# A change to a kernel

A Trainium2 kernel in Tile. Each change is traced through the code before it is run; then its result is given, and at the end why.

## The inputs

From the reference program:

~~~python
D_MODEL = 2048
BATCH = 1
SEQ = 256
DEPTH = 1
MLA_HEADS = 8
MLA_Q_RANK = 512
MLA_KV_RANK = 512
MLA_NOPE = 128
MLA_ROPE = 64
MLA_V = 128
ROPE_THETA = 10000.0
FOX_HEADS = 8
FOX_HEAD_DIM = 128
MIX_WIDTH = MLA_HEADS * MLA_V + FOX_HEADS * FOX_HEAD_DIM
Q_BLOCK = 128
OFF_CQ = 0
OFF_CKV = OFF_CQ + MLA_Q_RANK
OFF_KR = OFF_CKV + MLA_KV_RANK
OFF_FQ = OFF_KR + MLA_ROPE
OFF_FK = OFF_FQ + FOX_HEADS * FOX_HEAD_DIM
OFF_FV = OFF_FK + FOX_HEADS * FOX_HEAD_DIM
OFF_FF = OFF_FV + FOX_HEADS * FOX_HEAD_DIM
IN_WIDTH = OFF_FF + FOX_HEADS
PEER_HEADS = 8
PEER_NKEYS = 128
PEER_EXPERTS = PEER_NKEYS * PEER_NKEYS
PEER_KEY_DIM = 128
PEER_TOPK = 16
PEER_TOKEN_BLOCK = 128
PLE_DIM = 256
ALPHA = (2 * DEPTH) ** 0.25
BETA = (8 * DEPTH) ** -0.25
NORM_EPS = 1e-6
NEG_INF = -1e30
kernel_name = "hybrid_mla_fox_peer_deepnorm"
_drawn_inputs = setup_inputs
def setup_inputs(seed: int = 0) -> dict:
    key = jax.random.key(seed)
    ks = jax.random.split(key, 24)
    f32 = jnp.float32
    def nrm(k, shape, scale):
        return jax.random.normal(k, shape, f32) * scale
    L = DEPTH
    return {
        "x": nrm(ks[0], (BATCH, SEQ, D_MODEL), 1.0),
        "p": nrm(ks[1], (DEPTH, BATCH, SEQ, PLE_DIM), 1.0),
        "positions": jnp.broadcast_to(jnp.arange(SEQ, dtype=jnp.int32)[None, :], (BATCH, SEQ)),
        "w_in": nrm(ks[2], (L, D_MODEL, IN_WIDTH), D_MODEL ** -0.5),
        "b_forget": 1.0 + nrm(ks[3], (L, FOX_HEADS), 0.5),
        "g_q_norm": 1.0 + nrm(ks[4], (L, MLA_Q_RANK), 0.02),
        "w_uq": nrm(ks[5], (L, MLA_Q_RANK, MLA_HEADS * (MLA_NOPE + MLA_ROPE)), MLA_Q_RANK ** -0.5),
        "g_kv_norm": 1.0 + nrm(ks[6], (L, MLA_KV_RANK), 0.02),
        "w_ukv": nrm(ks[7], (L, MLA_KV_RANK, MLA_HEADS * (MLA_NOPE + MLA_V)), MLA_KV_RANK ** -0.5),
        "w_out": nrm(ks[8], (L, MIX_WIDTH, D_MODEL), BETA * MIX_WIDTH ** -0.5),
        "ln1_g": 1.0 + nrm(ks[9], (L, D_MODEL), 0.02),
        "ln1_b": nrm(ks[10], (L, D_MODEL), 0.02),
        "peer_wq": nrm(ks[11], (L, D_MODEL, PEER_HEADS * PEER_KEY_DIM), D_MODEL ** -0.5),
        "peer_keys1": nrm(ks[12], (L, PEER_HEADS, PEER_NKEYS, PEER_KEY_DIM // 2), (PEER_KEY_DIM // 2) ** -0.5),
        "peer_keys2": nrm(ks[13], (L, PEER_HEADS, PEER_NKEYS, PEER_KEY_DIM // 2), (PEER_KEY_DIM // 2) ** -0.5),
        "peer_u": nrm(ks[14], (L, PEER_EXPERTS, D_MODEL), D_MODEL ** -0.5),
        "peer_v": nrm(ks[15], (L, PEER_EXPERTS, D_MODEL), BETA * PEER_HEADS ** -0.5),
        "ple_wgate": nrm(ks[16], (L, D_MODEL, D_MODEL), D_MODEL ** -0.5),
        "ple_wproj": nrm(ks[17], (L, PLE_DIM, D_MODEL), BETA * PLE_DIM ** -0.5),
        "ln2_g": 1.0 + nrm(ks[18], (L, D_MODEL), 0.02),
        "ln2_b": nrm(ks[19], (L, D_MODEL), 0.02),
    }
def setup_inputs(seed=0):
    import zlib
    import numpy as np
    out = dict(_drawn_inputs(seed))
    spreads = {}
    factors = {'g_q_norm': 8.0, 'g_kv_norm': 8.0, 'ln2_g': 2.848, 'ln2_b': 2.912}
    for name, (base, spread) in spreads.items():
        noise = np.random.default_rng([zlib.crc32(name.encode()), seed]).standard_normal(out[name].shape)
        drawn = base * np.exp(spread * noise) if base else spread * noise
        out[name] = __import__('jax').numpy.asarray(drawn.astype(out[name].dtype))
    for name, factor in factors.items():
        out[name] = (out[name] * factor).astype(out[name].dtype)
    return out
~~~

## The kernel

This version passes the check below. Parts that the changes do not touch are left out, as marked.

~~~python
from contextlib import ExitStack
import numpy as np
import concourse.bass as bass
import concourse.tile as tile
from concourse import mybir
from concourse._compat import with_exitstack
F32 = mybir.dt.float32
F32R = mybir.dt.float32r
BF16 = mybir.dt.bfloat16
I32 = mybir.dt.int32
U32 = mybir.dt.uint32
AF = mybir.ActivationFunctionType
OP = mybir.AluOpType
AX = mybir.AxisListType
P = 128
T = 256
D = 2048
KT = D // P
NH = 8
NK = 128
TOPK = 16
ALPHA = 2.0 ** 0.25
EPS = 1e-6
NEG = -1e30
C = 4
NCH = NK // C
# ... lines 27 to 36 left out
def block_kernel(ctx: ExitStack, tc: tile.TileContext, xT, xn, cst, pos, wz, wkf, wfv, wuq, wuk, wuv, wo, wq, wg, wp,
                 pT, keysT, lnrows, ut, vt, out):
    nc = tc.nc
    V, S, G, PE = nc.vector, nc.scalar, nc.gpsimd, nc.tensor
    keep = ctx.enter_context(tc.tile_pool(name="keep", bufs=1))
    stream = ctx.enter_context(tc.tile_pool(name="stream", bufs=1))
    psum = ctx.enter_context(tc.tile_pool(name="psum", bufs=1, space=bass.MemoryType.PSUM))
    dram = ctx.enter_context(tc.tile_pool(name="dram", bufs=1, space=bass.MemoryType.DRAM))
    def bank(tag, name):
        return psum.tile([P, 512], F32, name=name, tag=tag, bufs={"A": 4, "B": 2, "C": 2}[tag])
    def load(src, w=2048):
        r = stream.tile([P, w], F32, name="raw", tag="raw", bufs=3)
        nc.sync.dma_start(r, src)
        return r
    def split(src, lo_eng=None, w=1024):
        hi = stream.tile([P, w], F32R, name="hi", tag="hi", bufs=5)
        lo = stream.tile([P, w], F32R, name="lo", tag="lo", bufs=5)
        S.copy(hi, src)
        (lo_eng or V).tensor_tensor(lo, src, hi.bitcast(F32), op=OP.subtract)
        return hi, lo
    def pieces(src, lo_eng=None):
        r = load(src)
        for i in range(2):
            yield split(r[:, i * 1024:(i + 1) * 1024], lo_eng[i] if isinstance(lo_eng, tuple) else lo_eng)
    def b8(name, shape, dt=F32):
        return keep.tile(shape, dt, name=name, tag="b8", bufs=4)
# ... lines 63 to 70 left out
    acc = keep.tile([P, 2, D], F32, name="acc")
    NHL = [keep.tile([P, KT, 2, T], F32R, name="hl", tag="hl")]
    ph1 = ctx.enter_context(ExitStack())
    p1 = ph1.enter_context(tc.tile_pool(name="p1", bufs=1))
    xhl = NHL[0]
    kfr = stream.tile([P, KT * 72], F32, name="kfr", tag="raw", bufs=3)
    kfw = []
    for g in range(2):
        r = stream.tile([P, 2048], F32, name="raw", tag="raw", bufs=3)
        for q in range(2):
            c = slice((2 * g + q) * 288, (2 * g + q + 1) * 288)
            nc.sync.dma_start(kfr[:, c], wkf[:, c])
            nc.sync.dma_start(r[:, q * 1024:(q + 1) * 1024], xT[g][:, q * 1024:(q + 1) * 1024])
            kfw.append(split(kfr[:, c], w=288))
            rv = r[:, q * 1024:(q + 1) * 1024].rearrange("p (k t) -> p k t", t=T)
            ks = slice(g * 8 + q * 4, g * 8 + q * 4 + 4)
            S.copy(xhl[:, ks, 0], rv)
            V.tensor_tensor(xhl[:, ks, 1], rv, xhl[:, ks, 0].bitcast(F32), op=OP.subtract)
    nc.scalar.dma_start(cs, cst)
    def mm3(ps, whi, wlo, mov, first, last):
        PE.matmul(ps, whi, mov, start=first, stop=False)
        PE.matmul(ps[:, :T], wlo, mov[:, 0], start=False, stop=last)
    def fold(dst, ps, m=P, name="fold"):
        t = stream.tile([P, T], F32, name=name, tag="fold", bufs=4)
        S.copy(t[:m], ps[:m, T:])
        V.tensor_tensor(dst, ps[:m, :T], t[:m], op=OP.add)
    def zblock(src, dst, mov, lo_eng=None):
        ps = bank("A", "zps")
        k = 0
        for hi, lo in pieces(src, lo_eng):
            for j in range(8):
                c = slice(j * P, (j + 1) * P)
                mm3(ps, hi[:, c], lo[:, c], mov[:, k], k == 0, k == KT - 1)
                k += 1
        fold(dst, ps)
    def natural(psl, sts, hi, lo, first, last, n=512):
        nk = len(sts)
        for t in range(2):
            ts = slice(t * P, (t + 1) * P)
            for j in range(nk):
                c = slice(j * n, (j + 1) * n)
                st = sts[j]
                PE.matmul(psl[t], st[:, 0, ts], hi[:, c], start=first and j == 0, stop=False)
                PE.matmul(psl[t], st[:, 0, ts], lo[:, c], start=False, stop=False)
                PE.matmul(psl[t], st[:, 1, ts], hi[:, c], start=False, stop=last and j == nk - 1)
    def head_tile(name):
        return p1.tile([P, T], F32, name=name, tag="heads", bufs=17)
    kf = p1.tile([P, T], F32, name="kf")
    kps = bank("A", "zps")
    for g in range(4):
        hi, lo = kfw[g]
        for j in range(4):
            c = slice(j * 72, (j + 1) * 72)
            k = g * 4 + j
            PE.matmul(kps[:72], hi[:, c], xhl[:, k], start=k == 0, stop=False)
            PE.matmul(kps[:72, :T], lo[:, c], xhl[:, k, 0], start=False, stop=k == KT - 1)
    V.tensor_copy(identb, ident)
    V.tensor_copy(maskb, cc("mask"))
    fold(kf[:72], kps, 72)
    posi = p1.tile([P, T], I32, name="posi", tag="heads", bufs=17)
    nc.scalar.dma_start(posi, bass.AP(tensor=pos.tensor, offset=pos.offset, ap=[[0, P], [1, T]]))
# ... lines 132 to 136 left out
    V.tensor_scalar(ang, ang, cc("freq"), None, op0=OP.mult)
    MAGIC = 12582912.0
    V.tensor_scalar(rt[0], ang, float(1.0 / (2 * np.pi)), MAGIC, op0=OP.mult, op1=OP.add)
    V.tensor_scalar(rt[0], rt[0], MAGIC, None, op0=OP.subtract)
    c1 = 6.28125
    c2 = float(np.float32(np.round((2 * np.pi - c1) * 2 ** 20) / 2 ** 20))
    c3 = float(np.float32(2 * np.pi - c1 - c2))
    for c_ in (c1, c2, c3):
        V.scalar_tensor_tensor(ang, rt[0], -c_, ang, op0=OP.mult, op1=OP.add)
    PI = 3.1415925
    V.tensor_scalar(ang, ang, PI, -PI, op0=OP.min, op1=OP.max)
    S.activation(sinT, ang, AF.Sin)
    S.activation(rt[1], ang, AF.Sin, scale=0.5)
    V.tensor_tensor(rt[1], rt[1], rt[1], op=OP.mult)
    V.tensor_scalar(cosT, rt[1], -2.0, 1.0, op0=OP.mult, op1=OP.add)
    V.tensor_scalar(sinT, sinT, cc("sign"), None, op0=OP.mult)
    def rope(dst, lhs_plain, lhs_swap, src):
        a = bank("C", "rp")
        if lhs_plain is not None:
            PE.matmul(a[:, :T], lhs_plain, src, start=True, stop=True)
        PE.matmul(a[:, T:], lhs_swap, src, start=True, stop=True)
        t = head_tile("rtmp")
        V.tensor_tensor(t, a[:, T:], sinT, op=OP.mult)
        V.tensor_tensor(dst, src if lhs_plain is None else a[:, :T], cosT, op=OP.mult)
        V.tensor_tensor(dst, dst, t, op=OP.add)
# ... lines 162 to 166 left out
    V.tensor_scalar(f[0], kf[F0:F1], cc("bf", F0, F1), None, op0=OP.add)
    V.tensor_scalar(f[1], f[0], -1.0, None, op0=OP.mult)
    V.tensor_tensor(f[1], f[0], f[1], op=OP.min)
    S.activation(f[2], f[1], AF.Exp)
    V.tensor_scalar(f[1], f[2], 1.0, None, op0=OP.add)
    S.activation(f[2], f[1], AF.Ln)
    V.scalar_tensor_tensor(f[1], f[0], 0.0, f[2], op0=OP.min, op1=OP.subtract)
    V.tensor_tensor_scan(f[3], f[1], f[1], 0.0, op0=OP.add, op1=OP.bypass)
    fscale = P ** -0.5
    V.tensor_scalar(f[2], f[3], -1.0 / fscale, None, op0=OP.mult)
    negF = f[2]
    Fq = p1.tile([P, 2, NH], F32, name="Fq")
    fps = bank("C", "fps")
    for t in range(2):
        PE.transpose(fps[:, t * NH:(t + 1) * NH], f[3][:, t * P:(t + 1) * P], ident[F0:F1, F0:F1])
    V.tensor_copy(Fq, fps[:, :2 * NH].rearrange("p (t h) -> p t h", t=2))
    def values(srcs, sts_of):
        v = b8("vals", [P, 2, NH * P])
        for c, plist in enumerate(srcs):
            psl = [bank("A", "nat") for _ in range(2)]
            n = 2 * len(plist)
            i = 0
            for src in plist:
                for hi, lo in pieces(src):
                    natural(psl, sts_of(i), hi, lo, i == 0, i == n - 1)
                    i += 1
            for t in range(2):
                S.copy(v[:, t, c * 512:(c + 1) * 512], psl[t])
# ... lines 195 to 197 left out
    def compressed(blk0, gname):
        hl = b8("chl_" + gname, [P, 4, 2, T], F32R)
        z = [head_tile("cz") for _ in range(4)]
        ms = bank("C", "ms")
        for i in range(4):
            zblock(wz[blk0 + i], z[i], xhl)
            sq = head_tile("sq")
            S.activation(sq, z[i], AF.Square)
            PE.matmul(ms[:, :T], cc("mean"), sq, start=i == 0, stop=i == 3)
        rs = head_tile("rs")
        V.tensor_scalar(rs, ms[:, :T], EPS, None, op0=OP.add)
        S.activation(rs, rs, AF.Sqrt)
        V.reciprocal(rs, rs)
        for i in range(4):
            V.scalar_tensor_tensor(z[i], z[i], cc(gname)[:, i:i + 1], rs, op0=OP.mult, op1=OP.mult)
            S.copy(hl[:, i, 0], z[i])
            V.tensor_tensor(hl[:, i, 1], z[i], hl[:, i, 0].bitcast(F32), op=OP.subtract)
# ... lines 215 to 217 left out
    def attend(h, qT, kT, extra, scale, fcol, v):
        sps = bank("B", "sps")
        pr = p1.tile([P, 384], F32, name="pr", bufs=2)
        st = p1.tile([P, 2, 4], F32, name="st", bufs=2)
        for qb, (c0, n) in enumerate(((0, 128), (128, 256))):
            o = sps[:, c0:c0 + n]
            PE.matmul(o, qT[:, qb * P:(qb + 1) * P], kT[:, :n], start=True, stop=False)
            l, r = extra(qb, n)
            PE.matmul(o, l, r, start=False, stop=False)
            PE.matmul(sps[:, c0 + n - P:c0 + n], identb, maskb, start=False, stop=True)
            m, b, sm = (st[:, qb, i:i + 1] for i in range(3))
            V.reduce_max(m, o, axis=AX.X)
            if fcol is None:
                V.tensor_scalar(b, m, -scale, None, op0=OP.mult)
            else:
                fq_ = fcol[:, qb, h:h + 1]
                V.scalar_tensor_tensor(m, m, scale, fq_, op0=OP.mult, op1=OP.add)
                V.tensor_tensor(b, fq_, m, op=OP.subtract)
            S.activation(pr[:, c0:c0 + n], o, AF.Exp, bias=b, scale=scale, accum_out=sm)
            V.reciprocal(sm, sm)
            V.tensor_scalar(pr[:, c0:c0 + n], pr[:, c0:c0 + n], sm, None, op0=OP.mult)
        tps = bank("C", "tps")
        for i in range(3):
            PE.transpose(tps[:, i * P:(i + 1) * P], pr[:, i * P:(i + 1) * P], ident)
        pt = p1.tile([P, 384], F32, name="pt", bufs=2)
        S.copy(pt, tps[:, :384])
        po = bank("C", "po")
        PE.matmul(po[:, :T], v[:, 0, h * P:(h + 1) * P], pt[:, 0:256], start=True, stop=False)
        PE.matmul(po[:, P:T], v[:, 1, h * P:(h + 1) * P], pt[:, 256:384], start=False, stop=True)
        o = p1.tile([P, 2, T], F32R, name="oT", bufs=12)
        S.copy(o[:, 0], po[:, :T])
        V.tensor_tensor(o[:, 1], po[:, :T], o[:, 0].bitcast(F32), op=OP.subtract)
        return o
    o_fox = []
    for h in range(NH):
        q_, k_ = head_tile("fq"), head_tile("fk")
        zblock(wz[8 + 2 * h], q_, xhl)
        zblock(wz[9 + 2 * h], k_, xhl)
        o_fox.append(attend(
            h, q_, k_, lambda qb, n, h=h: (ident[F0:F1, F0 + h:F0 + h + 1].to_broadcast([8, P]), negF[:, :n]),
            fscale, Fq, fv))
    for t in range(2):
        nc.sync.dma_start(acc[:, t], xn[:, t])
    def up_blocks(srcs, mov, dsts):
        i = 0
        for src in srcs:
            for hi, lo in pieces(src):
                for b in range(2):
                    ps = bank("A", "zps")
                    for k in range(4):
                        c = slice((b * 4 + k) * P, (b * 4 + k + 1) * P)
                        mm3(ps, hi[:, c], lo[:, c], mov[:, k], k == 0, k == 3)
                    fold(dsts[i], ps)
                    i += 1
    qr_raw = [head_tile("qr") for _ in range(4)]
    up_blocks([wuq[2]], cq, qr_raw)
    qr = []
    for i in range(4):
        d_ = head_tile("qrr")
        rope(d_, None, cc("swap"), qr_raw[i])
        qr.append(d_)
    vm = values([[wuv[c]] for c in range(2)], lambda i: [ckv[:, 2 * i + j] for j in range(2)])
    mscale = 192.0 ** -0.5
    def wout_part(c, ktg0, heads, first):
        psl = [bank("A", "nat") for _ in range(2)]
        i = 0
        for g in range(2):
            for hi, lo in pieces(wo[c * 4 + ktg0 + g]):
                natural(psl, [heads[2 * i + j] for j in range(2)], hi, lo, i == 0, i == 3)
                i += 1
        for t in range(2):
            a = acc[:, t, c * 512:(c + 1) * 512]
            if first:
                V.scalar_tensor_tensor(a, a, ALPHA, psl[t], op0=OP.mult, op1=OP.add)
            else:
                V.tensor_tensor(a, a, psl[t], op=OP.add)
    o_mla = []
    for hg in range(2):
        qn = [head_tile("qn") for _ in range(4)]
        kn = [head_tile("kn") for _ in range(4)]
        up_blocks([wuq[hg]], cq, qn)
        up_blocks([wuk[hg]], ckv, kn)
        for j in range(4):
            h = hg * 4 + j
            r0 = 64 * (h % 2)
            o_mla.append(attend(
                h, qn[j], kn[j],
                lambda qb, n, h=h, r0=r0: (qr[h // 2][r0:r0 + 64, qb * P:(qb + 1) * P], kr[r0:r0 + 64, :n]),
                mscale, None, vm))
        for c in (2 * hg, 2 * hg + 1):
            wout_part(c, 2, o_fox, True)
    st1 = keep.tile([P, 2, 4, 6], F32, name="st1")
    for c in range(4):
# ... lines 311 to 330 stand in the diff
        return p2.tile(shape, dt, name=name, tag="tk", bufs=4)
    def c2(name, shape, dt=F32):
        return p2.tile(shape, dt, name=name, tag="c2", bufs=8)
    def c4(name, shape, dt=F32):
        return p2.tile(shape, dt, name=name, tag="c4", bufs=2)
    def ln_stats(stt, t, name):
        mv = keep.tile([P, 2], F32, name=name + "mv", bufs=2)
        V.bn_aggr(mv, stt[:, t])
        V.tensor_scalar(mv[:, 1:2], mv[:, 1:2], EPS, None, op0=OP.add)
# ... lines 340 to 352 stand in the diff
        ht = stream.tile([P, T], F32, name="ht", tag="fold", bufs=4)
# ... lines 354 to 380 stand in the diff
        V.match_replace(tmp, vals[:, 0:8], src, -3e38)
        V.max(vals[:, 8:16], tmp)
        V.max_index(idx[:, 8:16], vals[:, 8:16], tmp)
    tops = []
    for t in range(2):
        tv = p2.tile([P, 2, 3 * P], F32, name="tv", tag="tv", bufs=2)
        tops.append((tv[:, 0, :2 * P].rearrange("p (h i k) -> p h i k", h=NH, i=2),
                     tv[:, 1, :2 * P].bitcast(U32).rearrange("p (h i k) -> p h i k", h=NH, i=2),
                     tv[:, 0, 2 * P:].rearrange("p (h k) -> p h k", h=NH),
                     tv[:, 1, 2 * P:].bitcast(U32).rearrange("p (h k) -> p h k", h=NH)))
    def topk(t, h):
        hv, hi_, cv, ci = tops[t]
        tmp, cand = tk("ttmp", [P, 2 * P]), tk("cand", [P, 256])
        for i in range(2):
            top16(hv[:, h, i], hi_[:, h, i], sc[t][:, h, i * P:(i + 1) * P], tmp[:, i * P:(i + 1) * P])
        V.tensor_tensor(cand.rearrange("p (a b) -> p a b", a=TOPK),
# ... lines 397 to 459 stand in the diff
        cf = tk("cf", [P, 2, NH, TOPK])
        V.tensor_copy(hf, hi_)
# ... lines 462 to 536 stand in the diff
                                        ap=[[NK * TG, P], [P * NK * TG, T // TG], [1, C * TG]]))
        return gb
    def gated(c, j, gb):
        ga = gel.pop(c * C + j)
        gv = ga.rearrange("p (g t) -> p g t", t=TG)
        V.tensor_tensor(gv, gv, gb[:, :, j], op=OP.mult)
        at = c2("act", [P, 2, T], F32R)
        S.copy(at[:, 0], ga)
        V.tensor_tensor(at[:, 1], ga, at[:, 0].bitcast(F32), op=OP.subtract)
        acts[c, j] = at
    st2 = keep.tile([P, 2, 4, 6], F32, name="st2")
# ... lines 548 to 554 stand in the diff
        for t in range(2):
            ts = slice(t * P, (t + 1) * P)
            for q in range(2):
                cs_ = slice(q * 512, (q + 1) * 512)
                PE.matmul(ps[t][q], at[:, 0, ts], hi[:, cs_], start=j == 0, stop=False)
                PE.matmul(ps[t][q], at[:, 0, ts], lo[:, cs_], start=False, stop=False)
            for q in range(2):
                cs_ = slice(q * 512, (q + 1) * 512)
                PE.matmul(ps[t][q], at[:, 1, ts], hi[:, cs_], start=False, stop=j == C - 1)
        if j == C - 1:
            for t in range(2):
                for q in range(2):
                    a = acc[:, t, half * 1024 + q * 512:half * 1024 + (q + 1) * 512]
                    V.tensor_tensor(a, a, ps[t][q], op=OP.add)
    def vlast(half):
        c = NCH - 1
        vs = []
        for pr in range(2):
            vs += list(pieces(vt[c * 2 + half][:, pr * 2048:(pr + 1) * 2048]))
        for t in range(2):
            ts = slice(t * P, (t + 1) * P)
            ps = [bank("AABB"[2 * half + t], "vps") for q in range(2)]
            for j in range(C):
                hi, lo = vs[j]
                at = acts[c, j]
                for w, m, q in ((0, hi, 0), (0, hi, 1), (0, lo, 0), (0, lo, 1), (1, hi, 0), (1, hi, 1)):
                    PE.matmul(ps[q], at[:, w, ts], m[:, q * 512:(q + 1) * 512], start=j == 0 and w == 0 and m is hi,
                              stop=j == C - 1 and w == 1)
            for q in range(2):
                a = acc[:, t, half * 1024 + q * 512:half * 1024 + (q + 1) * 512]
                V.tensor_tensor(a, a, ps[q], op=OP.add)
                V.bn_stats(st2[:, t, 2 * half + q], a)
# ... lines 587 to 593 stand in the diff
    for c in range(NCH):
        if c + 1 < NCH:
            gb = gload(c + 1)
        for j in range(C):
            if nu < NK:
                ublock(nu)
                nu += 1
            if c + 1 < NCH:
                gated(c + 1, j, gb)
            if c + 1 < NCH:
                vpair(c, j // 2, j % 2)
    for half in range(2):
        vlast(half)
    r2 = [b8("r2", [P, D]) for _ in range(2)]
    for i in range(2):
        nc.scalar.dma_start(r2[i], bass.AP(tensor=lnrows.tensor, offset=lnrows.offset + (2 + i) * D,
                                           ap=[[0, P], [1, D]]))
    for t in range(2):
        mv = ln_stats(st2, t, "b")
        for c in range(4):
            cs_ = slice(c * 512, (c + 1) * 512)
            a = acc[:, t, cs_]
            V.scalar_tensor_tensor(a, a, mv[:, 0:1], r2[0][:, cs_], op0=OP.subtract, op1=OP.mult)
            V.scalar_tensor_tensor(a, a, mv[:, 1:2], r2[1][:, cs_], op0=OP.mult, op1=OP.add)
            if c % 2:
                cs2 = slice((c - 1) * 512, (c + 1) * 512)
                nc.sync.dma_start(out[t * P:(t + 1) * P, cs2], acc[:, t, cs2])
def _constants():
    c = np.zeros((P, CW), np.float32)
    i = np.arange(P)
    def put(name, a):
        c[:, CC[name][0]:CC[name][1]] = a
    put("ident", np.eye(P))
    sw = (i // 64) * 64 + (i % 64 + 32) % 64
# ... lines 628 to 644 left out
def _layout(x, p, positions, w_in, b_forget, g_q_norm, w_uq, g_kv_norm, w_ukv, w_out, ln1_g, ln1_b, peer_wq,
            peer_keys1, peer_keys2, peer_u, peer_v, ple_wgate, ple_wproj, ln2_g, ln2_b):
    A = np.ascontiguousarray
    def kmajor(w):
        k, n = w.shape
        return A(w.reshape(k // P, P, n).transpose(1, 0, 2)).reshape(P, -1)
    def chunked(w, g):
        k, n = w.shape
        a = w.reshape(k // (P * g), g, P, n // 512, 512).transpose(3, 0, 2, 1, 4)
        return A(a).reshape(-1, P, g * 512)
    x, w_in, w_uq, w_ukv, w_out = x[0], w_in[0], w_uq[0], w_ukv[0], w_out[0]
    d = {}
    xt = kmajor(A(x.T)).reshape(P, 2, 8 * T)
    d["xT"] = A(xt.transpose(1, 0, 2))
    d["xn"] = A(x.reshape(2, P, D).transpose(1, 0, 2))
    cst = _constants()
    def put(name, a):
        cst[:, CC[name][0]:CC[name][1]] = a
    put("gq", g_q_norm[0].reshape(4, P).T)
    put("gkv", g_kv_norm[0].reshape(4, P).T)
    put("l1g", ln1_g[0].reshape(KT, P).T)
    put("l1b", ln1_b[0].reshape(KT, P).T)
    cst[64:72, CC["bf"][0]] = b_forget[0]
    d["cst"] = cst
    d["pos"] = A(positions)
    cols = [OFF_CQ + i * P for i in range(4)] + [OFF_CKV + i * P for i in range(4)]
    for h in range(NH):
        cols += [OFF_FQ + h * P, OFF_FK + h * P]
    d["wz"] = np.stack([kmajor(w_in[:, c:c + P]) for c in cols])
    d["wkf"] = kmajor(np.concatenate([w_in[:, OFF_KR:OFF_FQ], w_in[:, OFF_FF:IN_W]], 1))
    d["wfv"] = chunked(w_in[:, OFF_FV:OFF_FF], 4)
    uq = w_uq.reshape(512, NH, 192)
    nope = [kmajor(uq[:, h, :128]) for h in range(NH)]
    rp = [kmajor(uq[:, 2 * i:2 * i + 2, 128:].reshape(512, 128)) for i in range(4)]
    d["wuq"] = np.stack([np.concatenate(s, 1) for s in (nope[:4], nope[4:], rp)])
    ukv = w_ukv.reshape(512, NH, 256)
    kn = [kmajor(ukv[:, h, :128]) for h in range(NH)]
    d["wuk"] = np.stack([np.concatenate(s, 1) for s in (kn[:4], kn[4:])])
    d["wuv"] = chunked(A(ukv[:, :, 128:]).reshape(512, 1024), 4)
# ... lines 684 to 690 stand in the diff
    d["lnrows"] = np.concatenate([ln1_g[0], ln1_b[0], ln2_g[0], ln2_b[0]])
    u = peer_u[0].reshape(NK, NK, KT, P)
    d["ut"] = A(u.transpose(1, 3, 2, 0)).reshape(NK, P, KT * NK)
    v = peer_v[0].reshape(NK, NCH, C, 2, 1024)
    d["vt"] = A(v.transpose(1, 3, 0, 2, 4)).reshape(NCH * 2, P, C * 1024)
    return d
_ORDER = ["xT", "xn", "cst", "pos", "wz", "wkf", "wfv", "wuq", "wuk", "wuv", "wo", "wq", "wg", "wp", "pT", "keysT",
          "lnrows", "ut", "vt"]
def kernel(**inputs):
    import concourse.bacc as bacc
    from concourse.bass_utils import run_bass_kernel_spmd
    d = _layout(**{k: np.asarray(v) for k, v in inputs.items()})
    nc = bacc.Bacc("TRN2", target_bir_lowering=False, num_devices=1)
    arrays, args = {}, []
    for name in _ORDER:
        a = np.ascontiguousarray(d[name])
        arrays[f"in_{name}"] = a
        args.append(nc.dram_tensor(f"in_{name}", a.shape, mybir.dt.from_np(a.dtype), kind="ExternalInput").ap())
    out = nc.dram_tensor("out_0", (T, D), F32, kind="ExternalOutput").ap()
    with tile.TileContext(nc) as tc:
        block_kernel(tc, *args, out)
    r = run_bass_kernel_spmd(nc, [arrays], core_ids=[0])
    return r.results[0]["out_0"].reshape(1, T, D)
~~~

## The check

Each version is built for the chip and then run in the instruction-level simulator with its race detector on. The run must end, and the outputs must be finite and agree with the reference within bounds. A version can fail by a data race, a semaphore race, a deadlock, NaN or inf, wrong values, a read of memory that it has not written, or a refusal by the build. The simulator fills memory that was never written with NaN and refuses most reads of bytes that still belong to an earlier tile. Tile gives a tile its slot at its first write; tiles of one tag take their slots in the order in which the code first writes them, while other ready work may be reordered; a deadlock over slots is found when the kernel is built.

## Change 1, to the kernel above

~~~diff
--- before.py
+++ after.py
@@ -311,20 +311,37 @@
         wout_part(c, 0, o_mla, False)
         for t in range(2):
             V.bn_stats(st1[:, t, c], acc[:, t, c * 512:(c + 1) * 512])
+    class Queue:
+        AHEAD = 3
+        def __init__(self, items):
+            self.items, self.raws, self.ready = items, [], []
+            self.used = 0
+        def advance(self, halves):
+            halves = min(halves, 2 * len(self.items))
+            while len(self.raws) < min((halves + 1) // 2 + 2, len(self.items)):
+                self.raws.append(load(self.items[len(self.raws)][0]))
+            while len(self.ready) < halves:
+                n = len(self.ready)
+                i = n % 2
+                self.ready.append(split(self.raws[n // 2][:, i * 1024:(i + 1) * 1024], self.items[n // 2][1][i]))
+        def get(self):
+            self.advance(self.used + 1 + self.AHEAD)
+            self.used += 1
+            return self.ready[self.used - 1]
+    TG = 32
+    TB = 8
+    NU = 13
+    queue = Queue([(wp[i], (G, G)) for i in range(2)] + [(wq[h], (V, G)) for h in range(NH)]
+                  + [(wg[i], (G, G)) for i in range(16)] + [(ut[b], (G, G)) for b in range(NU)])
     phl = stream.tile([P, 2, 2, T], F32R, name="phl", tag="hi", bufs=5)
     praw = load(pT, 512).rearrange("p (k t) -> p k t", k=2)
     S.copy(phl[:, :, 0], praw)
     V.tensor_tensor(phl[:, :, 1], praw, phl[:, :, 0].bitcast(F32), op=OP.subtract)
-    pp = [b8("pp", [P, D]) for _ in range(2)]
-    for c in range(4):
-        psl = [bank("A", "nat") for _ in range(2)]
-        r = load(wp[c], 1024)
-        hi, lo = split(r)
-        natural(psl, [phl[:, j] for j in range(2)], hi, lo, True, True)
-        for t in range(2):
-            S.copy(pp[t][:, c * 512:(c + 1) * 512], psl[t])
+    queue.advance(3)
     ph1.close()
     p2 = ctx.enter_context(tc.tile_pool(name="p2", bufs=1))
+    in_order = ctx.enter_context(ExitStack())
+    in_order.enter_context(tc.manual_schedule())
     def c1(name, shape, dt=F32):
         return p2.tile(shape, dt, name=name, tag="c1", bufs=16)
     def tk(name, shape, dt=F32):
@@ -340,13 +357,21 @@
         S.activation(mv[:, 1:2], mv[:, 1:2], AF.Sqrt)
         V.reciprocal(mv[:, 1:2], mv[:, 1:2])
         return mv
-    for t in range(2):
-        mv = ln_stats(st1, t, "a")
-        for c in range(4):
+    pp = [b8("pp", [P, D]) for _ in range(2)]
+    def project(c):
+        psl = [bank("A", "nat") for _ in range(2)]
+        hi, lo = queue.get()
+        natural(psl, [phl[:, j] for j in range(2)], hi, lo, True, True)
+        for t in range(2):
+            S.copy(pp[t][:, c * 512:(c + 1) * 512], psl[t])
+    mvs = [ln_stats(st1, t, "a") for t in range(2)]
+    for c in range(4):
+        project(c)
+        for t in range(2):
             a = acc[:, t, c * 512:(c + 1) * 512]
-            V.tensor_scalar(a, a, mv[:, 0:1], mv[:, 1:2], op0=OP.subtract, op1=OP.mult)
+            V.tensor_scalar(a, a, mvs[t][:, 0:1], mvs[t][:, 1:2], op0=OP.subtract, op1=OP.mult)
     hhl = keep.tile([P, KT, 2, T], F32R, name="hl", tag="hl")
-    for k in range(KT):
+    def transpose_h(k):
         hp = bank("B" if k % 2 else "C", "hp")
         for t in range(2):
             PE.transpose(hp[:, t * P:(t + 1) * P], acc[:, t, k * P:(k + 1) * P], ident)
@@ -354,27 +379,44 @@
         V.tensor_scalar(ht, hp[:, :T], cc("l1g")[:, k:k + 1], cc("l1b")[:, k:k + 1], op0=OP.mult, op1=OP.add)
         S.copy(hhl[:, k, 0], ht)
         V.tensor_tensor(hhl[:, k, 1], ht, hhl[:, k, 0].bitcast(F32), op=OP.subtract)
-    for c in range(D // T):
+    ky = c4("ky", [P, NH, P])
+    nc.sync.dma_start(ky, keysT.rearrange("p (h n) -> p h n", h=NH))
+    sc = [b8("sc", [P, NH, T]) for _ in range(2)]
+    qh = {}
+    def query_steps(heads):
+        ps = [bank("A", "zps") for _ in heads]
+        w = {}
+        for k in range(KT):
+            if k % 8 == 0 and len(heads) == 1:
+                w[0, k // 8] = queue.get()
+            elif k == 0:
+                for i in range(len(heads)):
+                    for g in range(2):
+                        w[i, g] = queue.get()
+            c = slice(k % 8 * P, (k % 8 + 1) * P)
+            for i in range(len(heads)):
+                hi, lo = w[i, k // 8]
+                mm3(ps[i], hi[:, c], lo[:, c], hhl[:, k], k == 0, k == KT - 1)
+            yield
+        for i, h in enumerate(heads):
+            qh[h] = stream.tile([P, T], F32, name="pq", tag="fold", bufs=4)
+            fold(qh[h], ps[i])
+    def scores(h):
+        for i in range(2):
+            sp = bank("BC"[i], "rsps")
+            for t in range(2):
+                PE.matmul(sp[:, t * P:(t + 1) * P], qh[h][i * 64:(i + 1) * 64, t * P:(t + 1) * P],
+                          ky[i * 64:(i + 1) * 64, h], start=True, stop=True)
+            for t in range(2):
+                S.copy(sc[t][:, h, i * P:(i + 1) * P], sp[:, t * P:(t + 1) * P])
+    def norm_rows(c):
         cs_ = slice(c * T, (c + 1) * T)
         for i, op in enumerate((OP.mult, OP.add)):
             row = c1("row", [P, T])
-            nc.scalar.dma_start(row, bass.AP(tensor=lnrows.tensor, offset=lnrows.offset + i * D + c * T,
-                                             ap=[[0, P], [1, T]]))
+            nc.sync.dma_start(row, bass.AP(tensor=lnrows.tensor, offset=lnrows.offset + i * D + c * T,
+                                           ap=[[0, P], [1, T]]))
             for t in range(2):
                 G.tensor_tensor(acc[:, t, cs_], acc[:, t, cs_], row, op=op)
-    ky = c4("ky", [P, NH, P])
-    nc.scalar.dma_start(ky, keysT.rearrange("p (h n) -> p h n", h=NH))
-    sc = [b8("sc", [P, NH, T]) for _ in range(2)]
-    def scores(h):
-        q_ = stream.tile([P, T], F32, name="pq", tag="fold", bufs=4)
-        zblock(wq[h], q_, hhl, (V, G))
-        for i in range(2):
-            sp = bank("BC"[i], "rsps")
-            for t in range(2):
-                PE.matmul(sp[:, t * P:(t + 1) * P], q_[i * 64:(i + 1) * 64, t * P:(t + 1) * P],
-                          ky[i * 64:(i + 1) * 64, h], start=True, stop=True)
-            for t in range(2):
-                S.copy(sc[t][:, h, i * P:(i + 1) * P], sp[:, t * P:(t + 1) * P])
     def top16(vals, idx, src, tmp):
         V.max(vals[:, 0:8], src)
         V.max_index(idx[:, 0:8], vals[:, 0:8], src)
@@ -397,63 +439,9 @@
                         hv[:, h, 0][:, :, None].to_broadcast([P, TOPK, TOPK]),
                         hv[:, h, 1][:, None, :].to_broadcast([P, TOPK, TOPK]), op=OP.add)
         top16(cv[:, h], ci[:, h], cand, tmp)
-    dve_order = tc.manual_schedule(engines={mybir.EngineType.DVE})
-    dve_order.__enter__()
-    for h in range(NH):
-        scores(h)
-        if h:
-            topk(0, h - 1)
-    topk(0, NH - 1)
-    for h in range(NH):
-        topk(1, h)
-    sgs = {}
-    for c in range(4):
-        psl = [bank("A", "nat") for _ in range(2)]
-        i = 0
-        for g in range(4):
-            for hi, lo in pieces(wg[c * 4 + g], G):
-                natural(psl, [hhl[:, 2 * i + j] for j in range(2)], hi, lo, i == 0, i == 7)
-                i += 1
-        for t in range(2):
-            sgs[c, t] = c2("sg", [P, 512])
-            S.activation(sgs[c, t], psl[t], AF.Sigmoid)
-    def embed(c):
-        for t in range(2):
-            cs_ = slice(c * 512, (c + 1) * 512)
-            sg = sgs[c, t]
-            V.tensor_tensor(pp[t][:, cs_], pp[t][:, cs_], sg, op=OP.mult)
-            V.scalar_tensor_tensor(acc[:, t, cs_], acc[:, t, cs_], ALPHA, pp[t][:, cs_], op0=OP.mult, op1=OP.add)
-    gel, acts = {}, {}
-    def ublock(b, ahead=False):
-        ups = bank("B", "ups")
-        k = 0
-        for hi, lo in pieces(ut[b], G if ahead else None):
-            for jj in range(8):
-                s_ = slice(jj * P, (jj + 1) * P)
-                if ahead:
-                    PE.matmul(ups[:, :T], hi[:, s_], hhl[:, k, 0], start=k == 0, stop=False)
-                    PE.matmul(ups[:, :T], hi[:, s_], hhl[:, k, 1], start=False, stop=False)
-                    PE.matmul(ups[:, :T], lo[:, s_], hhl[:, k, 0], start=False, stop=k == KT - 1)
-                    k += 1
-                    continue
-                mm3(ups, hi[:, s_], lo[:, s_], hhl[:, k], k == 0, k == KT - 1)
-                k += 1
-        ga = c1("uga", [P, T])
-        if ahead:
-            S.activation(ga, ups[:, :T], AF.Gelu)
-        else:
-            fold(ga, ups)
-            S.activation(ga, ga, AF.Gelu)
-        gel[b] = ga
-    nu = 0
-    def uahead(n):
-        nonlocal nu
-        while nu < n:
-            ublock(nu, True)
-            nu += 1
     iota16 = iota[:, :TOPK]
-    sel = []
-    def gates(t):
+    gst, sel = {}, {}
+    def gates_start(t):
         hv, hi_, cv, ci = tops[t]
         hf = tk("hf", [P, NH, 2, TOPK])
         cab = tk("cab", [P, 2, NH, TOPK], U32)
@@ -462,75 +450,185 @@
         V.tensor_scalar(cab[:, 0], ci, 4, None, op0=OP.arith_shift_right)
         V.tensor_scalar(cab[:, 1], ci, 15, None, op0=OP.bitwise_and)
         V.tensor_copy(cf, cab)
-        gi, gg = c1("gi", [P, 2, P]), c1("gg", [P, P])
-        for i in range(2):
-            for hh in range(2):
-                hs = slice(hh * 4, hh * 4 + 4)
-                sh = [P, 4, TOPK, TOPK]
-                oh = c4("oh", sh)
-                V.tensor_tensor(oh, cf[:, i, hs][:, :, :, None].to_broadcast(sh),
-                                iota16[:, None, None, :].to_broadcast(sh), op=OP.is_equal)
-                V.tensor_tensor(oh, oh, hf[:, hs, i][:, :, None, :].to_broadcast(sh), op=OP.mult)
-                V.tensor_reduce(gi[:, i, hh * 64:(hh + 1) * 64].rearrange("p (h k) -> p h k", h=4), oh,
-                                axis=AX.X, op=OP.add)
-        ge = tk("ge", [P, NH, TOPK])
-        gs = tk("gs", [P, NH])
+        ge = c1("ge", [P, NH, TOPK])
         V.tensor_tensor(ge, cv, cv[:, :, 0:1].to_broadcast([P, NH, TOPK]), op=OP.subtract)
-        S.activation(ge, ge, AF.Exp)
+        gst[t] = hf, cf, ge, c1("gi", [P, 2, P]), c1("gg", [P, P])
+    def gates_index(t, i, hh):
+        hf, cf, _, gi, _ = gst[t]
+        hs = slice(hh * 4, hh * 4 + 4)
+        sh = [P, 4, TOPK, TOPK]
+        oh = c4("oh", sh)
+        V.tensor_tensor(oh, cf[:, i, hs][:, :, :, None].to_broadcast(sh),
+                        iota16[:, None, None, :].to_broadcast(sh), op=OP.is_equal)
+        V.tensor_tensor(oh, oh, hf[:, hs, i][:, :, None, :].to_broadcast(sh), op=OP.mult)
+        V.tensor_reduce(gi[:, i, hh * 64:(hh + 1) * 64].rearrange("p (h k) -> p h k", h=4), oh,
+                        axis=AX.X, op=OP.add)
+    def gates_exp(t):
+        S.activation(gst[t][2], gst[t][2], AF.Exp)
+    def gates_norm(t):
+        ge, gg = gst[t][2], gst[t][4]
+        gs = c1("gs", [P, NH])
         V.tensor_reduce(gs, ge, axis=AX.X, op=OP.add)
         V.reciprocal(gs, gs)
         V.tensor_tensor(gg.rearrange("p (h k) -> p h k", h=NH), ge,
                         gs[:, :, None].to_broadcast([P, NH, TOPK]), op=OP.mult)
+    def gates_turn(t):
+        gi, gg = gst[t][3], gst[t][4]
         gp = bank("C", "gp")
         for i in range(3):
             PE.transpose(gp[:, i * P:(i + 1) * P], gi[:, i] if i < 2 else gg, ident)
-        gb = p2.tile([P, 5, P], BF16, name="gt", tag="gt", bufs=2)
+        gt = p2.tile([P, 5, P], BF16, name="gt", tag="gt", bufs=2)
         gr = c1("gr", [P, 2, P])
-        S.copy(gb[:, 0:2], gp[:, :256].rearrange("p (i t) -> p i t", i=2))
+        S.copy(gt[:, 0:2], gp[:, :256].rearrange("p (i t) -> p i t", i=2))
         S.copy(gr[:, 0], gp[:, 256:384])
-        V.tensor_copy(gb[:, 2], gr[:, 0])
-        V.tensor_tensor(gr[:, 1], gr[:, 0], gb[:, 2], op=OP.subtract)
-        V.tensor_copy(gb[:, 3], gr[:, 1])
-        V.tensor_tensor(gb[:, 4], gr[:, 1], gb[:, 3], op=OP.subtract)
-        sel.append(gb)
-    uahead(4)
-    gates(0)
-    gates(1)
-    for c in range(4):
-        embed(c)
-    TG = 32
-    TB = 8
-    AHEAD = 13
+        sel[t] = gt, gr
+    def gates_split(t):
+        gt, gr = sel[t]
+        V.tensor_copy(gt[:, 2], gr[:, 0])
+        V.tensor_tensor(gr[:, 1], gr[:, 0], gt[:, 2], op=OP.subtract)
+        V.tensor_copy(gt[:, 3], gr[:, 1])
+        V.tensor_tensor(gt[:, 4], gr[:, 1], gt[:, 3], op=OP.subtract)
+    sgs = {}
+    def embed(c):
+        for t in range(2):
+            cs_ = slice(c * 512, (c + 1) * 512)
+            V.tensor_tensor(pp[t][:, cs_], pp[t][:, cs_], sgs[c, t], op=OP.mult)
+            V.scalar_tensor_tensor(acc[:, t, cs_], acc[:, t, cs_], ALPHA, pp[t][:, cs_], op0=OP.mult, op1=OP.add)
+    gel, acts = {}, {}
+    def uhalves():
+        for b in range(NU):
+            ups = bank("B", "ups")
+            for g in range(2):
+                hi, lo = queue.get()
+                for j in range(8):
+                    k = g * 8 + j
+                    s_ = slice(j * P, (j + 1) * P)
+                    PE.matmul(ups[:, :T], hi[:, s_], hhl[:, k, 0], start=k == 0, stop=False)
+                    PE.matmul(ups[:, :T], hi[:, s_], hhl[:, k, 1], start=False, stop=False)
+                    PE.matmul(ups[:, :T], lo[:, s_], hhl[:, k, 0], start=False, stop=k == KT - 1)
+                if g:
+                    gel[b] = c1("uga", [P, T])
+                    S.activation(gel[b], ups[:, :T], AF.Gelu)
+                yield
     gd = dram.tile([T // TG, P, NK, TG], F32, name="gd")
     iot = p2.tile([P, P, TB], BF16, name="iot")
+    onehot, gsbs = {}, {}
+    def gate_onehots(b):
+        tok = b * TB
+        (gt, _), tl = sel[tok // P], tok % P
+        def row(i):
+            return gt[:, i, tl:tl + TB][:, None, :].to_broadcast([P, P, TB])
+        o1, o2 = c2("o1", [P, P, TB], BF16), c2("o2", [P, P, TB], BF16)
+        V.tensor_tensor(o1, iot, row(0), op=OP.is_equal)
+        V.tensor_tensor(o2, iot, row(1), op=OP.is_equal)
+        og = [c2("og", [P, P, TB], BF16) for _ in range(2)] + [o2]
+        for i in range(3):
+            V.tensor_tensor(og[i], o2, row(2 + i), op=OP.mult)
+        onehot[b] = o1, og
+    def gate_products(b):
+        o1, og = onehot.pop(b)
+        g, q = divmod(b, TG // TB)
+        if q == 0:
+            gsbs[g] = [b8("gsb", [P, NK // 2, TG]) for _ in range(2)]
+        gsb = gsbs[g]
+        for q4 in range(TB // 4):
+            gps = bank("C", "gps")
+            for j in range(4):
+                for i in range(3):
+                    PE.matmul(gps[:, j * P:(j + 1) * P], o1[:, :, q4 * 4 + j], og[i][:, :, q4 * 4 + j],
+                              start=i == 0, stop=i == 2)
+            gv = gps.rearrange("p (j n) -> p n j", j=4)
+            for i in range(2):
+                t0 = q * TB + q4 * 4
+                S.copy(gsb[i][:, :, t0:t0 + 4], gv[:, i * 64:(i + 1) * 64])
+        if q == TG // TB - 1:
+            for i in range(2):
+                nc.sync.dma_start(gd[g, :, i * 64:(i + 1) * 64], gsb[i])
+    q01 = query_steps((0, 1))
+    for k in range(KT + 2):
+        if k < KT:
+            transpose_h(k)
+        if k >= 2:
+            next(q01)
     V.tensor_copy(iot, iota[:, :, None].to_broadcast([P, P, TB]))
-    for g in range(T // TG):
-        gsb = [b8("gsb", [P, NK // 2, TG]) for _ in range(2)]
-        for q in range(TG // TB):
-            tok = g * TG + q * TB
-            gt, tl = sel[tok // P], tok % P
-            def row(i):
-                return gt[:, i, tl:tl + TB][:, None, :].to_broadcast([P, P, TB])
-            o1, o2 = c2("o1", [P, P, TB], BF16), c2("o2", [P, P, TB], BF16)
-            V.tensor_tensor(o1, iot, row(0), op=OP.is_equal)
-            V.tensor_tensor(o2, iot, row(1), op=OP.is_equal)
-            og = [c2("og", [P, P, TB], BF16) for _ in range(2)] + [o2]
-            for i in range(3):
-                V.tensor_tensor(og[i], o2, row(2 + i), op=OP.mult)
-            for q4 in range(TB // 4):
-                gps = bank("C", "gps")
-                for j in range(4):
-                    for i in range(3):
-                        PE.matmul(gps[:, j * P:(j + 1) * P], o1[:, :, q4 * 4 + j], og[i][:, :, q4 * 4 + j],
-                                  start=i == 0, stop=i == 2)
-                gv = gps.rearrange("p (j n) -> p n j", j=4)
-                for i in range(2):
-                    t0 = q * TB + q4 * 4
-                    S.copy(gsb[i][:, :, t0:t0 + 4], gv[:, i * 64:(i + 1) * 64])
+    for h in range(2, NH):
+        qs = query_steps((h,))
+        for k in range(KT):
+            next(qs)
+            if h == 2 and k == 1:
+                next(q01, None)
+            if k == 8:
+                scores(h - 2)
+                if h == 2:
+                    scores(1)
+        next(qs, None)
+        topk(0, h - 2)
+        norm_rows(h - 2)
+    todo = {}
+    def at(n, f, *a):
+        todo.setdefault(n, []).append((f, a))
+    at(0, scores, NH - 2)
+    at(1, scores, NH - 1)
+    for c in (6, 7):
+        at(c - 6, norm_rows, c)
+    order = [(0, 6), (0, 7)] + [(1, h) for h in range(NH)]
+    for i, (t, h) in enumerate(order):
+        at(2 + int(i * 1.6), topk, t, h)
+    for t in range(2):
+        n = 18 + 6 * t
+        at(n, gates_start, t)
         for i in range(2):
-            nc.scalar.dma_start(gd[g, :, i * 64:(i + 1) * 64], gsb[i])
-        uahead(4 + (g + 1) * (AHEAD - 4) // (T // TG))
-    dve_order.__exit__(None, None, None)
+            for hh in range(2):
+                at(n + 1 + 2 * i + hh, gates_index, t, i, hh)
+        at(n + 2, gates_exp, t)
+        at(n + 5, gates_norm, t)
+        at(n + 7 if t == 0 else n + 8, gates_turn, t)
+        at(n + 8, gates_split, t)
+    for c in range(4):
+        at(8 * c + 11, embed, c)
+    n = 0
+    for c in range(4):
+        psl = [bank("A", "nat") for _ in range(2)]
+        for i in range(8):
+            hi, lo = queue.get()
+            natural(psl, [hhl[:, 2 * i + j] for j in range(2)], hi, lo, i == 0, i == 7)
+            if i == 7:
+                for t in range(2):
+                    sgs[c, t] = c2("sg", [P, 512])
+                    S.activation(sgs[c, t], psl[t], AF.Sigmoid)
+            for f_, a_ in todo.pop(n, []):
+                f_(*a_)
+            n += 1
+    uh = uhalves()
+    next(uh)
+    gate_onehots(0)
+    next(uh)
+    for n in sorted(todo):
+        for f_, a_ in todo[n]:
+            f_(*a_)
+    done = 2
+    for b in range(T // TB):
+        if b + 1 < T // TB:
+            gate_onehots(b + 1)
+        gate_products(b)
+        while done < 2 + (b + 1) * 18 // (T // TB):
+            next(uh)
+            done += 1
+    for _ in uh:
+        pass
+    in_order.close()
+    def ublock(b):
+        ups = bank("B", "ups")
+        k = 0
+        for hi, lo in pieces(ut[b]):
+            for jj in range(8):
+                s_ = slice(jj * P, (jj + 1) * P)
+                mm3(ups, hi[:, s_], lo[:, s_], hhl[:, k], k == 0, k == KT - 1)
+                k += 1
+        ga = c1("uga", [P, T])
+        fold(ga, ups)
+        S.activation(ga, ga, AF.Gelu)
+        gel[b] = ga
     def gload(c):
         gb = c4("gb", [P, T // TG, C, TG])
         nc.scalar.dma_start(gb, bass.AP(tensor=gd.tensor, offset=gd.offset + c * C * TG,
@@ -548,7 +646,7 @@
     vps = {}
     def vstep(c, half, j, hi, lo):
         if j == 0:
-            tags = "BBCC" if c >= NCH - AHEAD // C and half else "AAAA"
+            tags = "BBCC" if c >= NCH - NU // C and half else "AAAA"
             vps[c, half] = [[bank(tags[2 * t + q], "vps") for q in range(2)] for t in range(2)]
         ps = vps[c, half]
         at = acts[c, j]
@@ -587,7 +685,7 @@
     def vpair(c, half, pr):
         for i, (hi, lo) in enumerate(pieces(vt[c * 2 + half][:, pr * 2048:(pr + 1) * 2048])):
             vstep(c, half, pr * 2 + i, hi, lo)
-    uahead(AHEAD + 3)
+    nu = NU
     gb = gload(0)
     for j in range(C):
         gated(0, j, gb)
@@ -684,7 +782,7 @@
     d["wo"] = chunked(w_out, 4)
     d["wq"] = np.stack([kmajor(peer_wq[0][:, h * P:(h + 1) * P]) for h in range(NH)])
     d["wg"] = chunked(ple_wgate[0], 4)
-    d["wp"] = chunked(ple_wproj[0], 2)
+    d["wp"] = A(chunked(ple_wproj[0], 2).reshape(2, 2, P, 1024).transpose(0, 2, 1, 3)).reshape(2, P, 2048)
     d["pT"] = kmajor(A(p[0, 0].T))
     k12 = np.concatenate([peer_keys1[0], peer_keys2[0]], 2)
     d["keysT"] = A(k12.transpose(2, 0, 1)).reshape(P, NH * NK)
~~~

### Trace

1. Hunks in order.
 - Queue: loads through tag `raw` (3 slots), splits through `hi` and `lo` (5 each), with `AHEAD = 3`. `phl` stays in `hi`, and `queue.advance(3)` runs before `ph1.close()`.
 - `in_order.enter_context(tc.manual_schedule())` replaces the DVE-only manual order. It names no engine and lasts until `in_order.close()`.
 - `project`: wp products into bank A, copies into `pp` (tag `b8`), then normalisation of `acc`.
 - `transpose_h`: the old body as a function, banks B and C, tag `fold`.
 - `query_steps`, `scores`, `norm_rows`: heads 0 and 1 together, banks A, B, C.
 - Gates cut into steps, some scratch moved from `tk` to `c1`, `sel` now a dict.
 - `uhalves`, `gate_onehots`, `gate_products`, and a `todo` table that places the work.
 - `AHEAD` becomes `NU` in `vstep` and at `nu = NU`. The `wp` layout is regrouped.

2. wp layout. `chunked(ple_wproj[0], 2)` gives [4, P, 1024]. `reshape(2, 2, P, 1024).transpose(0, 2, 1, 3)` puts chunk 2i in columns 0..1023 of row block i and chunk 2i+1 in columns 1024..2047. Queue halves 0..3 are therefore chunks 0..3, in the order of `project(c)`. Each [P, 1024] half holds two k-blocks of 512, which match `hi[:, c]` for j = 0, 1. The values match.

3. Numbering of queue halves. The items are wp[0], wp[1], wq[0], wq[1], wq[2] and so on, two halves each. Halves 0..3 are wp, 4 and 5 are wq[0], 6 and 7 are wq[1], 8 and 9 are wq[2]. `get()` at `used = n` calls `self.advance(self.used + 1 + self.AHEAD)`, which is n + 4, so halves 0..n+3 are split by then.

4. Can `raw` with 3 slots jam? `advance(9)` wants (9+1)//2+2 = 7 raws, so it loads item 6 while items 4 and 5 are resident. Item 3 (halves 6, 7) has been split by the previous `advance(8)`. At `advance(7)`, item 5 joins items 3 and 4, and item 2 (halves 4, 5) is already split. At `advance(3)` the load of item 3 stands before the split of item 0, but that load waits on the sync queue while the split runs on ScalarE and GpSimd. No cycle lies here.

5. Does `phl`, holding one `hi` slot, jam `project`? Before `get(0)` the live `hi` tiles are phl and halves 0..2, and `get(0)` adds half 3: five. `get(1)` splits half 4, and half 0 is done once the matmuls of `project(0)` finish, which precede it on TensorE. These matmuls need only earlier splits and `phl`. `get(2)` and `get(3)` reuse halves 1 and 2 likewise. With slots taken from those free, this passes; `phl` is released by `project(3)`.

6. First call of `query_steps((0, 1))`. The driver is `for k in range(KT + 2)`: `transpose_h(k)`, then `next(q01)` when k >= 2. When the generator body first runs, only `transpose_h(0)`, `(1)` and `(2)` have been written. Since `len(heads)` is 2, the branch `elif k == 0` runs `w[i, g] = queue.get()` four times with no matmul between them.
 - `get(4)`: `advance(8)`, half 7 split. Live: 4, 5, 6, 7.
 - `get(5)`: `advance(9)`, half 8 split. Live: 4, 5, 6, 7, 8, all five slots.
 - `get(6)`: `advance(10)`, half 9 split. A sixth tile is needed.
 - `get(7)`: `advance(11)`, half 10. A seventh.
 The `split` helper still says `tag="hi", bufs=5` and `tag="lo", bufs=5`; the diff leaves it alone.

7. Could half 9 still get a slot? Of the five holders, halves 5 and 7 serve k = 8..15, half 8 serves head 2, and halves 4 and 6 serve k = 0..7 through `hi, lo = w[i, k // 8]`. The earliest release is half 4, whose last reader is `mm3(ps[0], hi[:, c], lo[:, c], hhl[:, 7], ...)`, with half 6 one pair of matmuls later. So the first write of half 9, `S.copy(hi, src)`, must wait for matmuls at k = 7.

8. Can those matmuls run while ScalarE holds at that copy? They read `hhl[:, 7]`, written by `S.copy(hhl[:, k, 0], ht)` in `transpose_h(7)`. That call is written when the driver's k is 7, after the first `next(q01)` at k = 2. ScalarE thus has, in code order: copies for `hhl` 0..2, the split copies of halves 7, 8, 9 and 10, then the copies for `hhl` 3 and on. Under the all-engine manual order the copy of half 9 stands before the copy of `hhl` 3. Under that order the later copy cannot pass the waiting one.

9. The cycle: ScalarE's copy of half 9 waits for TensorE to finish half 4 at k = 7. TensorE at k = 3 waits for `hhl[:, 3]`. ScalarE's copy into `hhl[:, 3]` stands behind the copy of half 9. Even if only the `lo` tile were blocked, its GpSimd or VectorE write needs a `lo` slot held by the same halves, but `hi` already suffices. TensorE's own first matmuls at k = 0..2 may run and release nothing. Could ordinary reordering rescue it? Before this change the manual order named only `mybir.EngineType.DVE`; now it names none, and `in_order.close()` comes long after.

10. Is the four-half hold really unconditional? `heads` is the literal `(0, 1)`, `self.items` has 2 + 8 + 16 + 13 = 39 entries, so the clamp `min(halves, 2 * len(self.items))` is 78 and does not bite. No release of a half exists apart from its last accessor.

11. Remaining places, briefly. The single-head form calls `get` at k = 0 and 8, so one half in use plus three ahead is four live, within five. In `uhalves` and the gate loop each half is consumed before the next `get`, also four. `todo` places topk(0, 7) at 3 and topk(1, 7) at 16, ahead of `gates_start` at 18 and 24; `gates_split` at 26 and 32 precedes the one-hots of each token half: `sel[0]` exists before `gate_onehots(0)`, and entries at 32 are drained before block 1 is requested. `gates_turn(0)` at 25 precedes its split at 26; for t = 1 both stand at 32, turn first. `vstep`'s condition keeps the value 13 // 4 = 3. No operand here sends GpSimd to PSUM: its splits read `raw` in SBUF.

12. Weighing. The layout, the queue's raw slots and the late schedule hold up. The paired query heads need up to seven live halves in a five-slot ring while ScalarE is pinned to code order, and this arises on every schedule that respects the manual order. The forecast is that slot allocation finds no way forward at the split of half 9, so the build should report a deadlock before any number is computed.

Verdict before the run: it deadlocks (chance of passing: 4 in 100).

### Result

The version deadlocked.

~~~text
DeadlockException: Deadlock detected!
Tile hi_3352 (needed by I-3354, InstTensorCopy from kernel.py::54) is waiting for a slot of tag 'hi' (without tag= or offset=, a tile's tag is its name) of pool 'stream' (bufs=5); all of that tag's slots are held by hi_3244, hi_3266, hi_3290, hi_3342, hi_3348.
Tile raw_3356 (needed by I-3357, InstDMACopy from kernel.py::49) is waiting for a slot of tag 'raw' (without tag= or offset=, a tile's tag is its name) of pool 'stream' (bufs=3); all of that tag's slots are held by raw_3242, raw_3288, raw_3346.
If the tiles on a line above must be live at the same time, raise bufs= for their tag or give some of them another tag.
  line 808, in kernel: with tile.TileContext(nc) as tc:
~~~

## Trying a fix

Steps 6 to 9 found this fault: hi_3352 is half 9, and the five holders hi_3244 to hi_3348 are halves 4 to 8. raw_3356 (item 7, requested by advance(11)) only queues behind items 4, 5 and 6. The pair's lookahead must fit the ring.

~~~diff
--- before.py
+++ after.py
@@ -325,6 +325,6 @@
                 i = n % 2
                 self.ready.append(split(self.raws[n // 2][:, i * 1024:(i + 1) * 1024], self.items[n // 2][1][i]))
-        def get(self):
-            self.advance(self.used + 1 + self.AHEAD)
+        def get(self, ahead=AHEAD):
+            self.advance(self.used + 1 + ahead)
             self.used += 1
             return self.ready[self.used - 1]
@@ -393,5 +393,7 @@
                 for i in range(len(heads)):
                     for g in range(2):
-                        w[i, g] = queue.get()
+                        w[i, g] = queue.get(1)
+            elif k == 8:
+                queue.advance(queue.used + 2)
             c = slice(k % 8 * P, (k % 8 + 1) * P)
             for i in range(len(heads)):
~~~

The pair's gets now stop at half 8: five live tiles in five slots. At k == 8, halves 4 and 6 have had their last matmuls in code order, so half 9 has a slot. Head 2's get then adds halves 10 and 11, with raw items 5, 6 and 7 resident. Other gets keep four live halves. The remaining risk is a fault further on, in tags c1, c2 or b8 or in the space of p2; counted by code order, the tags fit. Chance of passing: 82 in 100.

The patched version passed the check.

The run confirms that a one-half look-ahead, with half 9 split at `k == 8`, lets the build finish and the values agree; it was not run on a chip. It does not test the two edits apart. The patch cures the fault and drops no other part of the change. It gives up some prefetch: halves 9 and 10 are split later than the change placed them. A harmless repeat remains: h = 3 calls `scores(1)` again.

## Why change 1 failed

The deciding rule is that a slot comes free only after its tile's last access, here a read. It is the allocator's, and here those reads needed work that stood behind the waiting write on an engine kept in code order. Before the change, `pieces` split each half of `wq` just before its own matmuls, and the manual order named only DVE, so ScalarE was not bound to code order.

On a chip. The build stops while the instructions are being ordered, so no program exists and nothing reaches a chip.

The trace in hindsight. Steps 6 to 9 decided it, and they hold. The message bears out their count of held slots, with a copy as the waiting instruction. Step 4 ends its raw count at `advance(9)` and does not reach the load of item 7, which is a consequence. Step 9 rested on reading the argument-less `tc.manual_schedule()` as covering ScalarE; the result fits that reading, and the listing does not show the builder's code. The trace named no second fault, and the patched version met none.

To carry over. When a prefetch queue feeds a consumer that takes several items before its first use, add the items held to the look-ahead and compare with `bufs`. Then check whether the reads that free a slot need work written after the blocked write on an engine kept in code order.
